# A change to a kernel

A Trainium2 kernel in raw Bass. Each change is traced through the code before it is run; then its result is given, and at the end why.

## The inputs

From the reference program:

~~~python
D_MODEL = 1024
BATCH = 1
SEQ = 512
DEPTH = 1
EPS = 1e-6
CHUNK = 128
SSD_INNER = D_MODEL
SSD_HEADDIM = 64
SSD_HEADS = SSD_INNER // SSD_HEADDIM
SSD_GROUPS = 2
SSD_STATE = 128
SSD_CONV = 4
SSD_CONV_DIM = SSD_INNER + 2 * SSD_GROUPS * SSD_STATE
LRU_WIDTH = D_MODEL
LRU_BLOCKS = 4
LRU_BLOCK = LRU_WIDTH // LRU_BLOCKS
LRU_CONV = 4
LRU_C = 8.0
RET_HEADS = 4
RET_QK_DIM = D_MODEL // (2 * RET_HEADS)
RET_V_DIM = D_MODEL // RET_HEADS
RET_WIDTH = RET_HEADS * RET_V_DIM
ROPE_BASE = 10000.0
FFN_DIM = 3 * D_MODEL
FFN_CONV = 3
N_BRANCHES = 3
IN_SPLITS = (SSD_INNER, SSD_CONV_DIM, SSD_HEADS, LRU_WIDTH, LRU_WIDTH,
             RET_HEADS * RET_QK_DIM, RET_HEADS * RET_QK_DIM, RET_WIDTH, RET_WIDTH,
             N_BRANCHES * D_MODEL)
IN_PROJ_DIM = sum(IN_SPLITS)
DEPTH_2 = 2
N_A_LAYERS = DEPTH_2 // 2
N_B_LAYERS = DEPTH_2 - N_A_LAYERS
D_FF = 2816
FFN_HALF = 0.5
MEM_TOKENS = 256
MEM_HEADS = 4
MEM_HEAD_DIM = 64
MEM_WIDTH = MEM_HEADS * MEM_HEAD_DIM
def setup_inputs(seed=0):
    out = dict(first_inputs(seed))
    for name, value in second_inputs(seed + 1).items():
        if name != "x":
            out[name + "_2"] = value
    return out
def setup_inputs(seed=0):
    import zlib
    import numpy as np
    out = dict(_drawn_inputs(seed))
    spreads = {}
    factors = {'ssd_conv_b': 2.708,
     'ssd_norm': 3.94,
     'lru_b_a': 8.0,
     'lru_b_i': 8.0,
     'norm_ffn': 2.726,
     'ffn_conv_b': 3.8,
     'mem_norm_g_2': 8.0,
     'g_mem_q_2': 8.0,
     'g_mem_k_2': 8.0,
     'g_q_lora_2': 8.0,
     'g_q_nope_2': 8.0,
     'g_q_rope_2': 8.0,
     'kv_norm_g_2': 8.0,
     'g_ckv_2': 8.0,
     'g_k_nope_2': 8.0,
     'g_k_rope_2': 8.0}
    for name, (base, spread) in spreads.items():
        noise = np.random.default_rng([zlib.crc32(name.encode()), seed]).standard_normal(out[name].shape)
        drawn = base * np.exp(spread * noise) if base else spread * noise
        out[name] = __import__('jax').numpy.asarray(drawn.astype(out[name].dtype))
    for name, factor in factors.items():
        out[name] = (out[name] * factor).astype(out[name].dtype)
    return out
~~~

## The kernel

This version passes the check below. Parts that the changes do not touch are left out, as marked.

~~~python
from contextlib import ExitStack
import numpy as np
import concourse.bass as bass
from concourse import mybir
F32 = mybir.dt.float32
F32R = mybir.dt.float32r
I32 = mybir.dt.int32
ALU = mybir.AluOpType
ACT = mybir.ActivationFunctionType
AX = mybir.AxisListType
P = 128
S = 512
D = 1024
DT = D // P
CH = S // P
EPS = 1e-6
KB = 8
RAW, HL = 4, 4
# ... lines 19 to 21 left out
H = S // 2
KH = KB // 2
# ... lines 24 to 50 left out
        self.n, self.t, self.s, self.panels, self.tiles, self.units = n, t, s, panels, tiles, units
def schedule():
    out, n, t, s = {}, 0, 0, 0
    for name, panels, tiles, units in STAGES:
# ... lines 55 to 57 left out
ST, PANELS = schedule()
# ... lines 59 to 62 left out
UNITS = F2
# ... lines 64 to 116 left out
        first = P * (self.chunks * (k % self.per) + e)
# ... lines 118 to 122 left out
    def columns(self, k, side, which, e=None):
# ... lines 124 to 145 left out
def build(nc, A, out):
    with ExitStack() as ctx:
        def sb(stack, name, shape, dt=F32):
            return stack.enter_context(nc.sbuf_tensor(name, shape, dt))
        def sem(name):
            return ctx.enter_context(nc.semaphore(name))
        with ExitStack() as landing:
            raw = sb(landing, "raw", [P, RAW, KB * P])
        w_lo = sb(ctx, "w_lo", [P, RAW, KB * P], F32R)
        w_hi = sb(ctx, "w_hi", [P, HL, KB * P], F32R)
        with ExitStack() as landing:
            gated_x = sb(landing, "gated_x", [P, 2 * DT, S])
        with ExitStack() as landing:
            gated_x_low = sb(landing, "gated_x_low", [P, 2 * DT, S], F32R)
        h_hi = sb(ctx, "h_hi", [P, DT, S], F32R)
        h_lo = sb(ctx, "h_lo", [P, DT, S], F32R)
        x = sb(ctx, "x", [P, DT, S])
        stage = sb(ctx, "stage", [P, 2, S])
        tmp = sb(ctx, "tmp", [P, 4, S])
        with ExitStack() as landing:
            cpad_low = sb(landing, "cpad_low", [P, 2, S + 4], F32R)
        cpad = sb(ctx, "cpad", [P, 2, S + 4])
# ... lines 168 to 220 left out
        with ExitStack() as two:
# ... lines 222 to 225 left out
            with ExitStack() as m:
                region = sb(m, "region", [P, 6 * DT, S])
# ... lines 228 to 310 left out
        left, right = slice(0, H), slice(H, S)
        RAW_OF = {"b11": 0, "b21": 1, "t1": 2, "t3": 3, "c": 4, "t2": 5, "t4": 6}
        HIGH_OF = {"b11": 0, "b21": 1, "t1": 2, "t2": 3, "c": 4, "t3": 5, "t4": 6}
        class HalfProducts:
# ... lines 315 to 318 left out
            def nth(self, u, i=None):
                return at(self.base + u, i, 2)
# ... lines 321 to 328 left out
            def unit_low(self, kind, p):
                return self.low[p][RAW_OF[kind]]
            def unit_high(self, kind):
                place = 2 * self.after.n + HIGH_OF[kind]
                return w_hi[:, place // 2 % HL, S * (place % 2):S * (place % 2) + S]
            def high_b(self):
                return w_hi[:, self.after.n % HL].rearrange("p (a n) -> p a n", n=S)
# ... lines 336 to 341 stand in the diff
                return self.gated[u] if i is None else pick(self.room, u, i, 2)
        tiles_of = lambda buf, first=0, last=None: [buf[:, j] for j in range(first, last or buf.shape[1])]
        thirds = lambda *bufs: [r[:].rearrange("p k n -> p (k n)")[:, S * j:S * j + S] for r in bufs for j in range(3 * KH // 2)]
        def places(hi, lo, rsv_hi, rsv_lo):
            return [(hi[:, k], lo[:, k], hi[:, KH + k], lo[:, KH + k], rsv_hi[:, k, 0:S], rsv_lo[:, k, 0:S],
                     rsv_hi[:, k, S:S + H], rsv_lo[:, k, S:S + H]) for k in range(KH)]
# ... lines 348 to 350 left out
        X_OF = {"a11": (0, left), "s3": (0, right), "a12": (2, left), "a22": (2, right), "r1": (4, left), "s2": (4, right),
                "v4": (6, slice(0, H))}
        in_region = lambda *js: [region[:, j] for j in js]
        low_in_region = lambda *js: [region_low[:, j] for j in js]
        def vcol(name, c, i=None, step=0):
            return col(vec, VCOL[name] + c, i, step)
# ... lines 357 to 369 stand in the diff
                             (tiles_of(pairs_a), tiles_of(pairs_b) + tiles_of(pairs_c)),
# ... lines 371 to 374 left out
        fourth_gated = (*range(3, 15), *range(25, 33), 44, 45)
# ... lines 376 to 385 stand in the diff
        SQUARED_AT = (0, 2, 3, DT + 3)
        latent_rms, x_square = region[:, 41], region[:, 47]
        last = HalfProducts(3, 1, norm_gain(5), rstd[:], ST["wo1"], ST["s1b_out"], places(last_hi, last_lo, last_rsv_hi, last_rsv_lo),
                            (tiles_of(last_pairs, 0, 7), tiles_of(last_pairs, 7)),
                            (tiles_of(last_pairs_low, 0, 7), tiles_of(last_pairs_low, 7)),
                            (last_pairs[:, 0:2], last_pairs[:, 7:9]), gated_x, 7, tiles_of(gated_x) + tiles_of(gated_c) + tiles_of(gated_d),
# ... lines 392 to 413 left out
        w_loaded = [sem(f"w_loaded{r}") for r in range(RAW)]
# ... lines 415 to 421 left out
        panel_done = sem("panel_done")
# ... lines 423 to 489 left out
        c_low = sem("c_low")
# ... lines 491 to 494 left out
        p2_done = sem("p2_done")
        p3_done = sem("p3_done")
# ... lines 497 to 500 left out
        c11_taken = sem("c11_taken")
        c12_taken = sem("c12_taken")
# ... lines 503 to 516 left out
        x_high = sem("x_high")
        x_low = sem("x_low")
# ... lines 519 to 594 left out
        def _(sp):
            wst = A["wstream"]
            sp.dma_start(vec[:, 0:DT], A["vec"][:, 0:DT]).then_inc(gain_loaded, 16)
            sp.dma_start(raw[:, 0], wst[0]).then_inc(w_loaded[0], 16)
            for j in range(DT // 2):
                sp.dma_start(x[:, 2 * j:2 * j + 2], A["x"][:, 2 * j:2 * j + 2]).then_inc(x_loaded[j], 16)
            sp.dma_start(raw[:, 1], wst[1]).then_inc(w_loaded[1], 16)
            sp.dma_start(mats[:, 0:2], A["mats"][:, 0:2]).then_inc(ones_loaded, 16)
            sp.dma_start(mats[:, 2:], A["mats"][:, 2:]).then_inc(const_loaded, 16)
            sp.dma_start(vec[:, DT:], A["vec"][:, DT:]).then_inc(const_loaded, 16)
            for n in range(2, RAW):
                sp.dma_start(raw[:, n], wst[n]).then_inc(w_loaded[n], 16)
            def load(n, i=None):
                sp.wait_ge(panel_done, at(n + 1, i, RAW))
                src = wst[n + RAW] if i is None else wst[bass.ds(i * RAW + (n + RAW), 1)].rearrange("a p n -> (a p) n")
                sp.dma_start(raw[:, n % RAW], src).then_inc(w_loaded[n % RAW], 16)
            def loads(first, last):
                rounds = (last - first) // RAW
                if rounds > 1:
                    with sp.Fori(0, rounds) as i:
                        for n in range(first, first + RAW):
                            load(n, i)
                    first += rounds * RAW
                for n in range(first, last):
                    load(n)
            def unit_load(f, u, i=None, kinds=("t1", "b", "c", "t3")):
                p = u % 2
                src = A["pairs"][f.base + u] if i is None else A["pairs"][bass.ds(i * 2 + (f.base + u), 1)].rearrange("a p n -> (a p) n")
                later = i is not None
                if "t1" in kinds:
                    if later:
                        sp.wait_ge(p5_done, f.nth(u - 1, i))
                    half = slice(2 * S, 3 * S) if summed_on_chip(f, u, i) else slice(0, S)
                    sp.dma_start(f.unit_raw("t1", p), src[:, half]).then_inc(t1_loaded[p], 16)
                if "b" in kinds:
                    if later:
                        sp.wait_ge(p2_done, f.nth(u - 1, i))
                    sp.dma_start(f.raw_b[p], src[:, 0:2 * S].rearrange("p (a n) -> p a n", n=S)).then_inc(b_loaded[p], 16)
                if "c" in kinds:
                    if later:
                        sp.wait_ge(p3_done, f.nth(u - 1, i))
                    sp.dma_start(f.unit_raw("c", p), src[:, 3 * S:4 * S]).then_inc(c_loaded[p], 16)
                if "t3" in kinds:
                    if later:
                        sp.wait_ge(p7_done, f.nth(u - 1, i))
                    sp.dma_start(f.unit_raw("t3", p), src[:, 2 * S:3 * S]).then_inc(t3_loaded[p], 16)
            def other_units(f):
                with sp.Fori(0, (UNITS - 2) // 2) as i:
# ... lines 643 to 650 stand in the diff
            other_units(first)
            loads(ST["s0a_out"].n, ST["mem0"].n + 4)
            unit_load(third, 0)
            loads(ST["mem0"].n + 4, ST["conv"].n + 3)
            unit_load(third, 1)
            loads(ST["conv"].n + 3, ST["s0b_out"].n)
            other_units(third)
# ... lines 658 to 666 stand in the diff
            loads(st.n + 23, ST["s1a_out0"].n)
            other_units(fourth)
            loads(ST["s1a_out0"].n, ST["wo1"].n)
            sp.wait_ge(mla_pairs.scored, mla_pairs.count(mla_pairs.steps - 1, 1))
            unit_load(last, 0)
            unit_load(last, 1)
            loads(ST["wo1"].n, ST["s1b_out"].n)
            other_units(last)
            loads(ST["s1b_out"].n, PANELS - RAW)
            for t in range(DT):
                sp.wait_ge(posted, ST["s1b_out"].s + t + 1)
                sp.dma_start(out[:, t], x[:, t]).then_inc(out_stored, 16)
            sp.wait_ge(out_stored, 16 * DT)
        @block.gpsimd
        def _(pool):
            def split_run(run):
                first, last = POOL_RUNS[run]
                def one(n, i=None):
                    pool.wait_ge(hi_ready, at(n + 1, i, RAW))
# ... lines 686 to 719 left out
            def unit_sums(f, u, i=None):
                p = u % 2
                src = A["pairs"][f.base + u] if i is None else A["pairs"][bass.ds(i * 2 + (f.base + u), 1)].rearrange("a p n -> (a p) n")
                if not summed_on_chip(f, u, i):
                    pool.wait_ge(t1_loaded[p], f.landed(u, i))
                    pool.dma_start(f.unit_raw("t1", p), src[:, 2 * S:3 * S], accum_op=ALU.add).then_inc(t1_summed[p], 16)
                pool.wait_ge(t3_loaded[p], f.landed(u, i))
                pool.dma_start(f.unit_raw("t3", p), src[:, 3 * S:4 * S], accum_op=ALU.add).then_inc(t3_summed[p], 16)
# ... lines 728 to 734 left out
            pool.wait_ge(posted, ST["s0a_out"].s + 8)
# ... lines 736 to 741 left out
            pool.wait_ge(p4_done, fourth.nth(UNITS))
# ... lines 743 to 753 left out
        def _(pe):
# ... lines 755 to 768 left out
            def tile_part(n, t, hi, lo, part, parts, ktiles, i=None, nstep=0, tstep=0, ready=None, cols=S, more=None,
# ... lines 770 to 776 left out
                ks = order or range(part * KB, min(part * KB + KB, ktiles))
# ... lines 778 to 827 left out
            def late_sum(two=False):
                late[0] += DT
                norm_sum(tile_squared, late[0], tiles=0)
                if two:
                    nc.tensor.matmul(ps[:, AUX + 1], ONES, spare[:, 0], start=True, stop=True).then_inc(ss_done, 1)
# ... lines 833 to 1049 left out
            for half in range(2):
                for part in range(4):
# ... lines 1052 to 1064 left out
                    mm.then_inc(panel_done, 1)
# ... lines 1066 to 1116 left out
            gemm("f1_in", h_hi, h_lo, new_x("wo"), in_second=late_sum)
            gemm("f1_out", mid1_hi, mid1_lo, (posted, lambda k: ST["f1_in"].s + k + 1), F1)
            def memory_turned(v_in, j, ready):
                pe.wait_ge(*ready)
                dst = aux_tile()
                for c in range(MEM // P):
# ... lines 1123 to 1131 stand in the diff
                        x1, x0 = f.x_rooms[k][room][:, cols], f.x_rooms[k][room + 1][:, cols]
                        start = first and k == 0
                        nc.tensor.matmul(dst, w1, x1, start=start, stop=False, skip_group_check=not first)
                        nc.tensor.matmul(dst, w1, x0, start=False, stop=False, skip_group_check=not first)
                        mm = nc.tensor.matmul(dst, w0, x1, start=False, stop=k == KH - 1, skip_group_check=not first)
                    return mm
                Z1, Z2, Z3 = range(3)
                def fourth(u, i=None):
# ... lines 1140 to 1154 stand in the diff
                def unit(u, i=None):
                    pe.wait_ge(b_low, f.nth_block(u, 1, i))
# ... lines 1157 to 1160 left out
                    half_products("b11", "a11", u, Z1, True).then_inc(p1_done, 1)
                    pe.wait_ge(t1_low, f.nth(u + 1, i))
# ... lines 1163 to 1170 stand in the diff
                    t, most, x0 = f.after.t, range(KH - 1), 4 * KH * f.index
                    wide = f.entry is not None
                    pe.wait_ge(b_low, f.nth_block(0, 2))
                    pe.wait_ge(drained, t - BANKS + 1)
                    pe.wait_ge(x_low, x0 + 4 * KH - (4 if wide else 3))
                    p1 = half_products("b11", "a11", 0, Z1, True, most if wide else range(KH))
                    if not wide:
                        p1.then_inc(p1_done, 1)
                    pe.wait_ge(drained, t - BANKS + 2)
                    half_products("b21", "a12", 0, Z3, True, most)
# ... lines 1181 to 1186 stand in the diff
                    pe.wait_ge(x_low, x0 + 4 * KH - 2)
                    half_products("b21", "a12", 0, Z3, True, (KH - 1,)).then_inc(p2_done, 1)
# ... lines 1189 to 1195 stand in the diff
                    for u in (2, 3):
                        unit(u, i)
                for u in range(2 + 2 * f.rounds, UNITS):
                    unit(u)
                pe.wait_ge(c21_taken, f.nth(UNITS - 1))
                gemm(out, f.gated_hi, f.gated_lo, (mid_split, lambda k: f.base + k + 1), F2, between=(KH, lambda: fourth(UNITS - 1)))
# ... lines 1202 to 1236 left out
            def middle(j):
                if j == 5:
                    first_values(1)
                if j < 6:
                    first_scores(j - 2)
                if 3 <= j < 7:
                    first_turned(j - 3, 0)
                if j == 7:
                    first_values(3)
# ... lines 1246 to 1252 left out
            seven_products(fourth, "s1a_out0")
# ... lines 1254 to 1257 left out
            small_tile(st.n + 2, st.t + 2, h_hi, h_lo)
# ... lines 1259 to 1268 stand in the diff
            hs[0] += DT
            st = ST["mla_in"]
            for j in range(5):
                tile_part(st.n + j, st.t + j, h_hi, h_lo, 0, 1, KB, ready=(h_ready, h_tile) if j == 0 else None)
                if j == 0:
                    late_sum()
            latent_sum(tmp[:, 0], ONES, 3)
            st = ST["ukv"]
            for g in range(3):
# ... lines 1278 to 1286 left out
                mm.then_inc(panel_done, 1)
# ... lines 1288 to 1300 left out
            def uq_gemm(g, between=None):
# ... lines 1302 to 1311 left out
                mm.then_inc(panel_done, 1)
# ... lines 1313 to 1413 left out
        def _(act):
# ... lines 1415 to 1645 left out
            def branch_gate(half):
                tiles = sg[:, 4 * half:4 * half + 4]
# ... lines 1648 to 1723 left out
            def seven_products(f):
                def half_high(kind, high, u, i=None):
                    nc.scalar.activation(f.unit_high(kind), f.unit_raw(kind, u % 2), ACT.Copy).then_inc(high, 1)
                def high_b(u, i=None):
                    act.wait_ge(b_loaded[u % 2], f.landed(u, i))
                    if u:
                        act.wait_ge(p2_done, f.nth(u, i))
                    else:
                        act.wait_ge(panel_done, f.after.n - 3)
                    nc.scalar.activation(f.high_b(), f.raw_b[u % 2], ACT.Copy).then_inc(b_high, 1)
# ... lines 1734 to 1750 left out
                def high_c(u, i=None):
                    act.wait_ge(c_loaded[u % 2], f.landed(u, i))
                    if u:
                        act.wait_ge(p3_done, f.nth(u, i))
                    else:
                        act.wait_ge(panel_done, f.after.n - 1)
                    half_high("c", c_high, u)
                def high_t3(u, i=None):
# ... lines 1759 to 1761 left out
                    else:
                        act.wait_ge(panel_done, f.after.n - 1)
                    half_high("t3", t3_high, u)
                def high_t4(u, i=None):
# ... lines 1766 to 1768 left out
                    else:
                        act.wait_ge(panel_done, f.after.n)
# ... lines 1771 to 1777 left out
                def halved(q):
                    k = q // 2
                    za_hi, _, _, _, rs_hi, _, v4_hi, _ = f.x_rooms[k]
                    if q % 2 == 0:
                        act.wait_ge(sums_made, 3 * (KH * f.index + k) + 1)
                        nc.scalar.activation(za_hi, f.z_room(q), ACT.Copy).then_inc(x_high, 1)
                        return
                    act.wait_ge(sums_made, 3 * (KH * f.index + k) + 2)
                    nc.scalar.activation(rs_hi, tmp[:, 2], ACT.Copy).then_inc(x_high, 1)
                    act.wait_ge(sums_made, 3 * (KH * f.index + k) + 3)
                    nc.scalar.activation(v4_hi, tmp[:, 3, left], ACT.Copy).then_inc(x_high, 1)
# ... lines 1789 to 1794 left out
                def gained(q, between=None):
                    c, k = PAIRED[q], q // 2
                    x_posted(q)
                    if f.entry is None and k:
                        act.wait_ge(x_low, 4 * (KH * f.index + k - 1) + 2)
# ... lines 1800 to 1810 left out
                def first_copied(u, i=None):
# ... lines 1812 to 1815 left out
                    elif u:
                        act.wait_ge(x_low, 4 * KH * (f.index + 1) - 2)
                    nc.scalar.activation(tmp[:, p, left], f.unit_bank(p, 0), ACT.Copy).then_inc(p1_copied, 1)
                def fifth_copied(u, i=None):
                    p = u % 2
                    act.wait_ge(p5_done, f.nth(u + 1, i))
                    nc.scalar.activation(stage[:, p, right], f.unit_bank(p, 1), ACT.Copy).then_inc(p5_copied, 1)
# ... lines 1823 to 1826 left out
                def beside_first(c, part):
# ... lines 1828 to 1832 left out
                    if (c, part) == (7, 1):
                        act.wait_ge(panel_done, f.after.n - 2)
# ... lines 1835 to 1844 left out
                def beside(c, part):
                    if (c, part) in ((5, 1), (6, 1)):
                        pair(c - 5)
                    if (c, part) == (7, 1):
                        act.wait_ge(panel_done, f.after.n - 2)
                        pair(2)
                        high_t1(0)
                    if (c, part) == (7, 2):
                        gained(6)
                        halved(6)
                        high_b(0)
                        high_t2(0)
                        high_c(0)
                def entered_by_columns():
                    for q in range(DT - 1):
# ... lines 1860 to 1881 stand in the diff
                    first_copied(0)
# ... lines 1883 to 1897 left out
                def unit(u, i=None):
# ... lines 1899 to 1901 left out
                    if u == 1:
                        act.wait_ge(p4_done, f.nth(1))
                        nc.scalar.activation(tmp[:, 0, right], f.unit_bank(0, 0), ACT.Copy).then_inc(c21_taken, 1)
# ... lines 1905 to 1925 left out
                def last_unit():
# ... lines 1927 to 1932 left out
                    act.wait_ge(p2_done, f.nth(UNITS))
                    high(f.after.n)
                    gated_high(3, 7)
                    act.wait_ge(p6_done, f.nth(UNITS))
                    high(f.after.n + 1)
                    gated_high(7, 9)
                    act.wait_ge(p7_done, f.nth(UNITS))
                def last_gates(c, part):
                    if c == part == 0:
                        gated_high(9, 18)
                        act.wait_ge(p4_done, f.nth(UNITS))
# ... lines 1944 to 1988 left out
            run_fourth("s1a_out0")
            act.wait_ge(sin_in, 2)
            nc.scalar.activation(rope2, rope2, ACT.Sin).then_inc(sin_done, 1)
# ... lines 1992 to 1998 stand in the diff
            gemm("s1a_out", to_stage("s1a_out"), parts=3, during=latent_roots)
# ... lines 2000 to 2009 left out
            for g in range(3):
                split(st.n + g + 1)
                if g == 0:
                    latent_root(acc[:], 3 * P)
                    act.wait_ge(side_loaded, 80)
                    act.wait_ge(panel_done, st.n)
# ... lines 2016 to 2019 left out
                for m in range(4):
# ... lines 2021 to 2023 left out
                    else:
                        act.wait_ge(panel_done, st.n + g + 1)
# ... lines 2026 to 2102 left out
        def _(dve):
# ... lines 2104 to 2614 left out
            def seven_products(f):
# ... lines 2616 to 2619 left out
                def low_b11(u, i=None):
                    dve.wait_ge(b_high, f.nth(u + 1, i))
                    v.tensor_tensor(f.unit_low("b11", u % 2), f.unit_raw("b11", u % 2), f.unit_high("b11").bitcast(F32), ALU.subtract)\
                        .then_inc(b_low, 1)
                def low_b21(u, i=None):
                    dve.wait_ge(t4_made, f.nth(u + 1, i))
                    v.tensor_tensor(f.unit_low("b21", u % 2), f.unit_raw("b21", u % 2), f.unit_high("b21").bitcast(F32), ALU.subtract)\
                        .then_inc(b_low, 1)
                def low_t1(u, i=None):
                    dve.wait_ge(t2_made, f.nth(u + 1, i))
                    half_low("t1", t1_high, t1_low, u, i)
# ... lines 2631 to 2637 left out
                def low_c(u, i=None):
                    dve.wait_ge(t2_made, f.nth(u + 1, i))
                    half_low("c", c_high, c_low, u, i)
                def sum_t1(u):
# ... lines 2642 to 2644 left out
                    v.tensor_tensor(f.unit_raw("t1", p), f.unit_raw("t1", p), f.unit_raw("b11", p), ALU.add).then_inc(t1_made, 1)
                def sum_t2(u, i=None):
                    p = u % 2
                    if summed_on_chip(f, u, i):
                        dve.wait_ge(t1_made, 1)
                    else:
                        dve.wait_ge(t1_summed[p], f.t1_landed(u, i))
                    dve.wait_ge(c_loaded[p], f.landed(u, i))
                    v.tensor_tensor(f.unit_raw("t2", p), f.unit_raw("t1", p), f.unit_raw("c", p), ALU.add).then_inc(t2_made, 1)
# ... lines 2654 to 2659 left out
                def halved_sums(q):
                    k = q // 2
                    dve.wait_ge(z_made, DT * f.index + q + 1)
                    if q % 2 == 0:
                        z = f.z_room(q)
                        v.tensor_tensor(z[:, right], z[:, left], z[:, right], ALU.subtract).then_inc(sums_made, 1)
                        return
                    z = f.z_room(q - 1)
                    dve.wait_ge(sums_made, 3 * (KH * f.index + k) + 1)
                    done(v.scalar_tensor_tensor(out=tmp[:, 2, right], in0=z[:, right], scalar=-1.0, in1=tmp[:, 1, right],
                                                op0=ALU.mult, op1=ALU.subtract))
                    v.tensor_tensor(tmp[:, 2, left], tmp[:, 2, right], z[:, left], ALU.add).then_inc(sums_made, 1)
                    v.tensor_tensor(tmp[:, 3, left], tmp[:, 2, right], tmp[:, 1, left], ALU.add).then_inc(sums_made, 1)
# ... lines 2673 to 2685 left out
                def sum_lows(k):
# ... lines 2687 to 2690 left out
                    v.tensor_tensor(v4_lo, tmp[:, 3, left], v4_hi.bitcast(F32), ALU.subtract).then_inc(x_low, 1)
# ... lines 2692 to 2714 left out
                def beside_first(c, part):
# ... lines 2716 to 2722 left out
                    if (c, part) == (7, 1):
                        dve.wait_ge(panel_done, f.after.n - 2)
# ... lines 2725 to 2727 left out
                        sum_t2(0)
                    if (c, part) == (7, 2):
# ... lines 2730 to 2738 stand in the diff
                    if (c, part) == (7, 1):
                        dve.wait_ge(panel_done, f.after.n - 2)
                        pair(2)
                        sum_t2(0)
                        low_t1(0)
                    if (c, part) == (7, 2):
                        halved_sums(6)
                        halved_lows(6)
# ... lines 2747 to 2752 stand in the diff
                        drained_tile(st.t + q)
                        xt = x[:, PAIRED[q]]
                        v.tensor_tensor(xt, xt, stage[:, (st.s + q) % 2], ALU.add).then_inc(posted, 1)
                        if q:
# ... lines 2757 to 2765 stand in the diff
                            squares_added(q - 1)
                        if 0 < q < DT - 1:
# ... lines 2768 to 2776 stand in the diff
                    halved_lows(DT - 1)
                def entered():
# ... lines 2779 to 2781 left out
                def first_left(u, i=None):
                    p = u % 2
                    dve.wait_ge(p1_copied, f.nth(u + 1, i))
                    dve.wait_ge(p2_done, f.nth(u + 1, i))
                    v.tensor_tensor(tmp[:, p, left], tmp[:, p, left], f.unit_bank(p, 2), ALU.add).then_inc(c11_taken, 1)
                def between_right(u, i=None):
                    p = u % 2
                    dve.wait_ge(p5_copied, f.nth(u + 1, i))
                    dve.wait_ge(p6_done, f.nth(u + 1, i))
                    v.tensor_tensor(stage[:, p, left], stage[:, p, right], f.unit_bank(p, 0), ALU.subtract).then_inc(e_taken, 1)
                def second_right(u, i=None):
                    p = u % 2
                    dve.wait_ge(p7_done, f.nth(u + 1, i))
                    v.tensor_tensor(stage[:, p, right], stage[:, p, right], f.unit_bank(p, 0), ALU.subtract).then_inc(c22_taken, 1)
                def first_right(u, i=None):
# ... lines 2797 to 2803 stand in the diff
                    v.tensor_tensor(tmp[:, p, left], tmp[:, p, left], f.rms[:, left], ALU.mult)
                def second_left(u, i=None):
                    p = u % 2
                    dve.wait_ge(p4_done, f.nth(u + 1, i))
                    v.tensor_tensor(tmp[:, p, right], f.unit_bank(p, 0), f.rms[:, right], ALU.mult).then_inc(c21_taken, 1)
                def unit_mid(u, i=None):
                    p = u % 2
                    dve.wait_ge(gate_done, f.nth(u + 1, i))
                    dve.wait_ge(c12_taken, f.nth(u + 1, i))
                    tile = f.gated_tile(u, i)
                    v.tensor_tensor(tile, tmp[:, p], stage[:, p], ALU.mult).then_inc(mid_made, 1)
                def unit(u, i=None):
# ... lines 2816 to 2834 left out
                    low_b11(u + 1, i)
                    low_t1(u + 1, i)
                    low_b21(u + 1, i)
                    low_t4(u, i)
# ... lines 2839 to 2845 stand in the diff
                    low_t3(0)
                    between_right(0)
                    low_b11(1)
                    if f.entry is None:
                        sum_t2(1)
                        sum_t4(1)
                    low_t1(1)
                    low_t4(0)
# ... lines 2854 to 2872 stand in the diff
                    unit(2)
# ... lines 2874 to 2885 left out
                def gated_low(first, last):
                    for k in range(first, last):
                        dve.wait_ge(mid_high, f.nth(k + 1))
                        v.tensor_tensor(f.gated_lo[:, k], f.gated_tile(k), f.gated_hi[:, k].bitcast(F32), ALU.subtract).then_inc(mid_split, 1)
                def last_unit():
                    u = UNITS - 1
                    second_right(u - 1)
                    first_right(u - 1)
                    low_t2(u)
                    low_c(u)
# ... lines 2896 to 2904 stand in the diff
                    low_t4(u)
                    gated_low(3, 7)
                    second_right(u)
                    first_right(u)
# ... lines 2909 to 2923 left out
            def unnormed(c, i):
                st, xt, final = ST["f1_out"], x[:, c], vcol("norm_final", c)
                z, square = (tmp[:, 0], tmp[:, 0]) if c == 6 else (tmp[:, 2], tmp[:, 3])
                v.tensor_tensor(xt, xt, stage[:, (st.s + c) % 2], ALU.add).then_inc(posted, 1)
# ... lines 2928 to 2957 left out
            def memory_drain(j):
                st = ST["mem0"]
                dve.wait_ge(panel_done, st.n + j + 1)
# ... lines 2961 to 3074 left out
            def kv_input(c, part):
# ... lines 3076 to 3080 left out
                dve.wait_ge(p4_done, fourth.nth(UNITS))
# ... lines 3082 to 3099 left out
            dve.wait_ge(panel_done, n + 1)
# ... lines 3101 to 3110 left out
            def latent_key(c, part):
# ... lines 3112 to 3114 left out
                    v.tensor_tensor(tmp[:, 0], tmp[:, 0], tmp[:, 1], ALU.add).then_inc(sq_ready, 1)
                    v.tensor_tensor(tmp[:, 2], krope[:, 0], krope[:, 0], ALU.mult).then_inc(sq_ready, 1)
# ... lines 3117 to 3129 stand in the diff
                    turn(krope[:, 0])
            x_gemm("s1a_out", fourth_rest_post, 0, parts=3, during=latent_key)
# ... lines 3132 to 3173 left out
            def memory_value(j):
                st = ST["uq"]
                t = st.t + MEM1_TILE[j]
                dve.wait_ge(panel_done, st.n + MEM1_PANEL[j] + 1)
# ... lines 3178 to 3231 left out
def wide(w, to=P):
# ... lines 3233 to 3239 left out
    part, o = {}, 0
    for name, n in names:
        part[name], o = w[:, o:o + n], o + n
# ... lines 3243 to 3304 left out
def kernel(**inputs):
    from concourse import bacc
    from concourse.bass_utils import run_bass_kernel_spmd
    I = {k: np.asarray(a) for k, a in inputs.items()}
# ... lines 3309 to 3312 left out
        I[name] = np.concatenate([I[name].reshape(-1), np.zeros(P - SSD_HEADS, np.float32)])
    for name in ("g_mem_q_2", "g_mem_k_2", "g_q_rope_2", "g_k_rope_2"):
        I[name] = np.repeat(I[name].reshape(-1, 1, 64), 2, 1)
    vecs = np.concatenate([I[name].reshape(n, P) for name, n in VECS]).T
    tiles = lambda a: a.reshape(a.shape[-2], DT, P).transpose(2, 1, 0)
# ... lines 3318 to 3329 left out
~~~

## The check

Each version is built for the chip and then run in the instruction-level simulator with its race detector on. The run must end, and the outputs must be finite and agree with the reference within bounds. A version can fail by a data race, a semaphore race, a deadlock, NaN or inf, wrong values, a read of memory that it has not written, or a refusal by the build. The simulator fills memory that was never written with NaN and refuses most reads of bytes that still belong to an earlier tile.

## Change 1, to the kernel above

~~~diff
--- before.py
+++ after.py
@@ -336,6 +336,9 @@
             def unit_bank(self, p, which):
                 t = self.after.t
                 return ps[:, ((t % BANKS, (t + 1) % BANKS, (t + 2) % BANKS), ((t + 3) % BANKS, AUX + 2, AUX + 3))[p][which], 0:H]
+            @property
+            def first_p3(self):
+                return self.unit_bank(1, 2)
             def z_room(self, q):
                 return z_room(q) if self.entry is None else z_room_turned(q)
             def gated_tile(self, u, i=None):
@@ -357,13 +360,18 @@
         norm_gain = lambda j: lambda c: vcol("norm_g_2", 8 * j + c)
         both_gains = small[:, 100:108]
         both, both_squares = region[:, 15], (region[:, 46], region[:, 47])
+        def low_slot(st):
+            k = 2 * (RAW + st.n % RAW)
+            return gated_x[:, k:k + 2], [gated_x[:, k], gated_x[:, k + 1]], [gated_x_low[:, k], gated_x_low[:, k + 1]]
+        first_b, first_b_raw, first_b_low = low_slot(ST["s0a_out"])
+        fourth_b, fourth_b_raw, fourth_b_low = low_slot(ST["s1a_out0"])
         first_gated = (*range(32, 48), *range(16, 22))
         first = HalfProducts(0, None, lambda c: both_gains[:, c:c + 1], both, ST["f1_out"], ST["s0a_out"],
                              entered_places(((cpad_low[:, 0, 4:], cpad_low[:, 1, 4:], spare_low[:, 1]), low_in_region(24, 25, 26),
                                              low_in_region(27, 28, 29), low_in_region(30, 31, 7))),
-                             (in_region(0, 1, 2, 3, 4, 5, 6), in_region(8, 9, 10, 11, 12, 13, 14)),
-                             (low_in_region(0, 1, 2, 3, 4, 5, 6), low_in_region(8, 9, 10, 11, 12, 13, 14)),
-                             (region[:, 0:2], region[:, 8:10]), region[:, 32:48], 7, in_region(*first_gated),
+                             (first_b_raw + in_region(2, 3, 4, 5, 6), in_region(8, 9, 10, 11, 12, 13, 14)),
+                             (first_b_low + low_in_region(2, 3, 4, 5, 6), low_in_region(8, 9, 10, 11, 12, 13, 14)),
+                             (first_b, region[:, 8:10]), region[:, 32:48], 7, in_region(*first_gated),
                              Parts(low_in_region(22, 23, *range(0, 7), *range(24, 32), 7, *range(8, 12))),
                              Parts(low_in_region(*first_gated)))
         third = HalfProducts(1, 0, norm_gain(2), rstd[:], ST["wo0"], ST["s0b_out"], places(h_hi, h_lo, rsv_hi, rsv_lo),
@@ -376,10 +384,10 @@
         fourth = HalfProducts(2, None, norm_gain(3), rstd[:], ST["s0b_out"], ST["s1a_out0"],
                               entered_places((low_in_region(0, 1, 2), (region_low[:, 43], spare_low[:, 1], cpad_low[:, 0, 4:]),
                                               low_in_region(18, 19, 20), low_in_region(21, 22, 23))),
-                              (in_region(33, 34) + [cpad[:, 1, 4:]] + in_region(35, 36, 15, 16), in_region(37, 38, 39, 40, 41, 42, 46)),
-                              (low_in_region(33, 34) + [cpad_low[:, 1, 4:]] + low_in_region(35, 36, 15, 16),
+                              (fourth_b_raw + [cpad[:, 1, 4:]] + in_region(35, 36, 15, 16), in_region(37, 38, 39, 40, 41, 42, 46)),
+                              (fourth_b_low + [cpad_low[:, 1, 4:]] + low_in_region(35, 36, 15, 16),
                                low_in_region(37, 38, 39, 40, 41, 42, 46)),
-                              (region[:, 33:35], region[:, 37:39]), region[:, 3:15], 5, in_region(*fourth_gated),
+                              (fourth_b, region[:, 37:39]), region[:, 3:15], 5, in_region(*fourth_gated),
                               Parts(low_in_region(17, 33, 34, 35, 36, 15, 16, 37, 38, 24, 47, *range(18, 24), 43)
                                     + [spare_low[:, 1]] + low_in_region(39, 40, 42)),
                               Parts(low_in_region(*fourth_gated)))
@@ -643,8 +651,10 @@
                     for u in (2, 3):
                         unit_load(f, u, i)
             st = ST["f1_out"]
-            loads(0, st.n + 22)
-            unit_load(first, 0)
+            loads(0, st.n + 21)
+            unit_load(first, 0, kinds=("b",))
+            loads(st.n + 21, st.n + 22)
+            unit_load(first, 0, kinds=("t1", "c", "t3"))
             loads(st.n + 22, st.n + 23)
             unit_load(first, 1)
             loads(st.n + 23, ST["s0a_out"].n)
@@ -658,9 +668,10 @@
             st = ST["s0b_out"]
             loads(st.n, st.n + 12)
             unit_load(fourth, 0, kinds=("t1",))
-            loads(st.n + 12, st.n + 22)
-            unit_load(fourth, 0, kinds=("c",))
-            unit_load(fourth, 0, kinds=("b", "t3"))
+            loads(st.n + 12, st.n + 21)
+            unit_load(fourth, 0, kinds=("b",))
+            loads(st.n + 21, st.n + 22)
+            unit_load(fourth, 0, kinds=("c", "t3"))
             unit_load(fourth, 1, kinds=("t1", "b"))
             loads(st.n + 22, st.n + 23)
             unit_load(fourth, 1, kinds=("c", "t3"))
@@ -1123,9 +1134,9 @@
                     mm = nc.tensor.transpose(dst[:, P * c:P * c + P], v_in[:, j, P * c:P * c + P], IDENT)
                 mm.then_inc(aux_done, 1)
             def seven_products(f, out):
-                def half_products(kind, x, u, which, first, ks=range(KH)):
+                def half_products(kind, x, u, which, first, ks=range(KH), dst=None):
                     room, cols = X_OF[x]
-                    dst = f.unit_bank(u % 2, which)
+                    dst = f.unit_bank(u % 2, which) if dst is None else dst
                     for k in ks:
                         sl = slice(P * k, P * k + P)
                         w1, w0 = f.unit_high(kind)[:, sl], f.unit_low(kind, u % 2)[:, sl]
@@ -1140,15 +1151,16 @@
                     pe.wait_ge(t4_low, f.nth(u + 1, i))
                     pe.wait_ge(c22_taken, f.nth(u + 1, i))
                     half_products("t4", "a22", u, Z1, False).then_inc(p4_done, 1)
-                def from_sixth(u, i=None, middle=None):
+                def from_sixth(u, i=None):
                     pe.wait_ge(t2_low, f.nth(u + 1, i))
                     pe.wait_ge(p1_copied, f.nth(u + 1, i))
                     half_products("t2", "s2", u, Z1, False).then_inc(p6_done, 1)
-                    pe.wait_ge(c_low, f.nth(u + 1, i))
-                    pe.wait_ge(c11_taken, f.nth(u + 1, i))
-                    half_products("c", "v4", u, Z3, True).then_inc(p3_done, 1)
-                    if middle:
-                        middle()
+                    if u:
+                        pe.wait_ge(c_low, f.nth(u + 1, i))
+                        pe.wait_ge(c11_taken, f.nth(u + 1, i))
+                        half_products("c", "v4", u, Z3, True).then_inc(p3_done, 1)
+                    else:
+                        late_sum(f is first)
                     pe.wait_ge(t3_low, f.nth(u + 1, i))
                     pe.wait_ge(e_taken, f.nth(u + 1, i))
                     half_products("t3", "s3", u, Z1, False).then_inc(p7_done, 1)
@@ -1163,8 +1175,7 @@
                     half_products("t1", "r1", u, Z2, True).then_inc(p5_done, 1)
                     fourth(u - 1, i)
                     pe.wait_ge(b_low, f.nth_block(u, 2, i))
-                    if u >= 2:
-                        pe.wait_ge(c12_taken, f.nth(u - 1, i))
+                    pe.wait_ge(c12_taken, f.nth(max(u - 1, 1), i))
                     half_products("b21", "a12", u, Z3, True).then_inc(p2_done, 1)
                     from_sixth(u, i)
                 def first_unit():
@@ -1181,6 +1192,8 @@
                     pe.wait_ge(t1_low, f.nth(1))
                     pe.wait_ge(drained, t - BANKS + 3)
                     half_products("t1", "r1", 0, Z2, True, most)
+                    pe.wait_ge(c_low, f.nth(1))
+                    half_products("c", "v4", 0, Z3, True, most, f.first_p3)
                     if wide:
                         pe.wait_ge(x_low, x0 + 4 * KH - 3)
                         half_products("b11", "a11", 0, Z1, True, (KH - 1,)).then_inc(p1_done, 1)
@@ -1189,7 +1202,8 @@
                     pe.wait_ge(x_low, x0 + 4 * KH - 1)
                     half_products("t1", "r1", 0, Z2, True, (KH - 1,)).then_inc(p5_done, 1)
                     pe.wait_ge(x_low, x0 + 4 * KH)
-                    from_sixth(0, middle=lambda: late_sum(f is first))
+                    half_products("c", "v4", 0, Z3, True, (KH - 1,), f.first_p3).then_inc(p3_done, 1)
+                    from_sixth(0)
                 first_unit()
                 unit(1)
                 with pe.Fori(0, f.rounds) as i:
@@ -1259,10 +1273,10 @@
             def turn(tile):
                 nc.tensor.matmul(aux_tile(), mat["half_turn"], tile, start=True, stop=True).then_inc(aux_done, 1)
             def latent_key(c, part):
-                if (c, part) == (0, 1):
+                if (c, part) == (0, 2):
                     latent_sum(tmp[:, 0], ONES, 1)
                     latent_sum(tmp[:, 2], mat["ones64"], 2)
-                if (c, part) == (2, 1):
+                if (c, part) == (2, 2):
                     pe.wait_ge(krope_normed, 1)
                     turn(krope[:, 0])
             gemm("s1a_out", fourth.gated_hi, fourth.gated_lo, ktiles=F2, during=latent_key)
@@ -1860,22 +1874,22 @@
                         drain(st.n + q, st.t + q, stage_slot(st.s + q))
                         if q < DT - 2:
                             split(st.n + q + 1)
-                        else:
-                            high_b(0)
                         if q % 2:
                             halved(q - 1)
                         gained(q)
+                        if q == DT - 3:
+                            high_b(0)
                         squared(q)
                         if q and q % 2 == 0:
                             halved(q - 1)
                     high_t1(0)
                     high_t2(0)
+                    high_c(0)
                     q = DT - 1
                     drain(st.n + q, st.t + q, stage_slot(st.s + q))
                     gained(q, lambda: halved(q - 1))
                     halved(q)
                     first_copied(0)
-                    high_c(0)
                 def entered():
                     gained(DT - 1)
                     halved(DT - 1)
@@ -1992,7 +2006,7 @@
             for j in range(3):
                 split(ST["ckv"].n + j + 1)
             def latent_roots(c, part):
-                if (c, part) == (0, 2):
+                if (c, part) == (1, 0):
                     latent_root(latent_rms, 2 * P)
                     latent_root(tmp[:, 1], 64)
                     aux[0] += 1
@@ -2730,9 +2744,10 @@
                         halved_sums(6)
                         halved_lows(6)
                         sum_t4(0)
-                        low_t1(0)
                         low_b11(0)
                         low_b21(0)
+                        low_t1(0)
+                        low_c(0)
                 def beside(c, part):
                     if (c, part) in ((5, 1), (6, 1)):
                         pair(c - 5)
@@ -2747,6 +2762,7 @@
                         sum_t4(0)
                         low_b11(0)
                         low_b21(0)
+                        low_c(0)
                 def entered_by_columns():
                     split(st.n + 1)
                     for q in range(DT):
@@ -2757,9 +2773,6 @@
                             halved_sums(q - 1)
                         if q < DT - 2:
                             split(st.n + q + 2)
-                        elif q == DT - 2:
-                            low_b11(0)
-                            low_b21(0)
                         if q in (1, 3):
                             sum_t2(q // 2)
                         if 0 < q < DT - 2:
@@ -2768,9 +2781,13 @@
                             halved_lows(q - 1)
                         if q in (1, 3):
                             sum_t4(q // 2)
+                        if q == DT - 3:
+                            low_b11(0)
+                            low_b21(0)
                         if q == DT - 2:
                             squares_added(q - 1)
                             low_t1(0)
+                            low_c(0)
                     low_t2(0)
                     halved_sums(DT - 1)
                     halved_lows(DT - 2)
@@ -2797,7 +2814,8 @@
                     p = u % 2
                     dve.wait_ge(e_taken, f.nth(u + 1, i))
                     dve.wait_ge(p3_done, f.nth(u + 1, i))
-                    v.tensor_tensor(stage[:, p, left], stage[:, p, left], f.unit_bank(p, 2), ALU.add).then_inc(c12_taken, 1)
+                    third_product = f.unit_bank(p, 2) if u else f.first_p3
+                    v.tensor_tensor(stage[:, p, left], stage[:, p, left], third_product, ALU.add).then_inc(c12_taken, 1)
                 def left_scaled(u, i=None):
                     p = u % 2
                     dve.wait_ge(c11_taken, f.nth(u + 1, i))
@@ -2839,7 +2857,6 @@
                 def all_units():
                     entered() if f.entry is None else entered_by_columns()
                     first_left(0)
-                    low_c(0)
                     if f.entry is not None:
                         squares_added(DT - 2)
                     both_squares_added() if f is first else squares_added(DT - 1)
@@ -2854,19 +2871,19 @@
                     second_right(0)
                     if f is first:
                         both_mean()
+                    first_right(0)
                     low_b21(1)
-                    first_right(0)
                     low_t2(1)
                     low_c(1)
                     dve.wait_ge(rms_done, norms[0] + 1)
                     norms[0] += 1
                     done(v.reciprocal(f.rms[:, left], f.rms[:, left]))
-                    sum_t2(2)
                     low_t3(1)
                     first_left(1)
                     left_scaled(1)
+                    sum_t2(2)
+                    between_right(1)
                     sum_t4(2)
-                    between_right(1)
                     low_b11(2)
                     low_t1(2)
                     done(v.reciprocal(f.rms[:, right], f.rms[:, right]))
@@ -2896,9 +2913,9 @@
                     gated_low(0, 1)
                     second_left(u - 1)
                     low_t3(u)
-                    gated_low(1, 3)
                     first_left(u)
                     left_scaled(u)
+                    gated_low(1, 3)
                     between_right(u)
                     unit_mid(u - 1)
                     split(f.after.n)
@@ -3117,13 +3134,13 @@
                 if c == 0 and part:
                     latent_input(2 * part - 2)
                     latent_input(2 * part - 1)
-                if (c, part) == (1, 0):
+                if (c, part) == (1, 1):
                     latent_reciprocal(latent_rms, 1)
-                if (c, part) == (1, 1):
+                if (c, part) == (1, 2):
                     latent_reciprocal(tmp[:, 1], 2)
-                if (c, part) == (1, 2):
+                if (c, part) == (2, 0):
                     latent_norm(tmp[:, 1], [krope[:, 0]], [vcol("g_k_rope_2", 0)], krope_normed)
-                if (c, part) == (2, 0):
+                if (c, part) == (2, 1):
                     latent_norm(latent_rms, [ckv[:, 0], ckv[:, 1]], [vcol("g_ckv_2", 0), vcol("g_ckv_2", 1)])
                 if (c, part) == (3, 1):
                     dve.wait_ge(sin_done, 1)
~~~

### Trace

1. The hunks in order.
 - `first_p3` names `unit_bank(1, 2)`, columns 0:H of PSUM bank AUX+3.
 - `low_slot(st)` gives pair k, k+1 with k = 2*(RAW + st.n % RAW) in `gated_x`/`gated_x_low`. The parity-0 `b11`/`b21` raw and low rooms of `first` and `fourth` move there from region 0,1 and 33,34.
 - SP: `unit_load(first, 0, kinds=("b",))` after `loads(0, st.n + 21)`; likewise for `fourth`.
 - PE: `half_products` gains `dst`; `from_sixth` runs product 3 only for u > 0, else `late_sum`; unit's `c12_taken` wait becomes unconditional; `first_unit` issues product 3 early into `first_p3`.
 - PE, ACT and DVE latent steps move one part later.
 - ACT: `high_b(0)` and `high_c(0)` move earlier.
 - DVE: `low_c(0)` moves earlier, `low_b11`/`low_b21` move, `first_right` reads `first_p3` for u = 0, and several unit steps are reordered.

2. Slot arithmetic. `raw` is [P, 4, 1024] fp32, 16 KiB per partition, and `w_lo` follows at the same size. `gated_x` is [P, 16, 512] fp32, 32 KiB, declared in a `landing` stack that has closed. The `raw` landing closes before `w_lo` is allocated, so `w_lo` overlays `raw`. `w_hi` follows at 16 KiB. The `gated_x` landing opens after `w_hi`, so it begins after `w_hi` and overlays `gated_x_low`, `h_hi` and `h_lo`.

3. The last point needs checking: does `gated_x` lie over `h_hi`/`h_lo`? `h_hi` is [P, 8, 512], 16 KiB, and `h_lo` is the same. So gated_x tiles 0..7 are `h_hi` and 8..15 are `h_lo`. With k = 2*(4 + n % 4), the pair is in 8..15, so the new rooms are two tiles of `h_lo`: the k-tiles 2*(n % 4) and the next one.

4. Is `h_lo` free when SP loads b of unit 0? For `first`, the stage before is `f1_out`, whose operands are `mid1_hi, mid1_lo`, not `h`. The last reader of `h_lo` before it is `f1_in`, and `loads(0, st.n + 21)` ends with a wait on `panel_done` of panel st.n + 21 - RAW... In `load(n)`, `wait_ge(panel_done, n + 1)` is with n = st.n + 20, hence 21 panels of `f1_out`. All of `f1_in` is done by then on PE's in-order stream. That closes the DMA write against `h_lo` reads by PE.

5. For `fourth`, the preceding stage is `s0b_out`, fed by `third.gated_hi/gated_lo`, with `third` using `places(h_hi, h_lo, rsv_hi, rsv_lo)` as x operands. Units of `third` finish before the gemm of `s0b_out`, except `between=(KH, lambda: fourth(UNITS - 1))`, inside its first tile. The wait at `loads(st.n + 12, st.n + 21)` reaches `panel_done` st.n + 21, past that. The PE readers of `h_lo` are finished.

6. Does a slot-dependent name matter? The function uses `st.n % RAW`, the number of the ring slot, and the name `low_slot` suggests `w_lo`. The weight low ring `w_lo` has RAW slots of 2 tiles (1024 = 2*512). The slot of panel st.n in a 16-tile overlay with RAW*2 = 8 tiles of `raw` first would be tiles 2*(RAW + n % RAW) if `gated_x` began at w_lo with `w_hi` behind it. By the printed stack, however, the landing opened after `w_hi` was entered into ctx. The layout depends on whether the allocator is a stack: `raw` being entered into a `landing` stack that closes before `w_lo` supports it.

7. Correction candidate: is the room shared with anything written in between? Who writes `h_hi`/`h_lo` during `f1_out` or `s0b_out`? For `first`, x comes by `entered_places` in cpad, spare and region, so no half operand is in `h`. The normed x goes to `za_hi` etc. in those rooms. A later h writer is the post of `s0a_out`, after the seven products. Parity-0 units load b into the room up to unit UNITS - 2; the last reads are DVE `low_b21`, and PE's read of `unit_low("b21")` up to p2. The memory stage `mem0` follows the `s0a_out` gemm, whose post writes x and then h.

8. Does the high ring also touch it? `high_b` writes `w_hi[:, self.after.n % HL]`, with HL = 4, and `unit_high` uses place 2*after.n + 0 or 1, the same slot. After.n is the index of the first panel of `s0a_out`, the same `st.n` passed to `low_slot`. That explains the name: low rooms are indexed alike. It does not alter bytes.

9. Could `gated_x` for `last` conflict? `last` uses `gated_x` as its gated room much later. `first_gated` is region tiles. The old places region 0, 1 were also part of `first`'s `gated_hi` Parts through `range(0, 7)`; those writes come by `gated_high(3, 7)` after `p2_done` of UNITS and remain valid, since the rooms now hold nothing. The replaced `fourth` rooms 33 and 34 likewise.

10. ACT `high_b(0)` waits `panel_done, f.after.n - 3` before writing slot after.n % 4 of `w_hi`. Panel after.n - 4 used that slot, so 4 panels back, count after.n - 3. In `entered_by_columns`, `high_b(0)` now stands at q == DT - 3 = 5, after `split(st.n + 6)` and `gained(5)`. The local st.n counts are column panels. If `f.after.n - 3` is the count after panel after.n - 4, with DT = 8 columns and three parts each (24 panels), after.n = st.n + 24 there and after.n - 4 = st.n + 20. On ACT, `split(st.n + q + 1)` for q 0..5 makes the highs of panels up to st.n + 7, so st there is an 8-panel stage and after.n = st.n + 8. Then `high_b(0)` needs panel st.n + 4 done, count st.n + 5; ACT at q = 5 has drained tile 5, so it is met.

11. That step describes `wide` stages: `f.entry is not None` is `third` and `last` with 8 panels. `high_c(0)` waits `panel_done, after.n - 1`, i.e. panel st.n + 6 done. It now stands before `drain(st.n + 7)`, after q = 6 was drained. No cycle: PE's panel 6 depends on the high and the low of panel st.n + 6, issued at q = 4. Panel 7's high is issued at q = 5 by `split(st.n + 6)`; at q = 6 there is no split. The index q + 1 = 6 at q = 5 is the last. Panel 7 must be split as well on DVE, which has `split(st.n + 1)` before its loop and `split(st.n + q + 2)` for q < 6, reaching st.n + 7. Both engines' old conditions are unchanged.

12. DVE in `entered_by_columns`: `low_b11(0)` at q == 5 waits `b_high`, ACT's q = 5 after `gained(5)`. `gained(5)` waits `x_posted(5)` and `x_low` only for entry None. DVE posts x at q = 5 earlier in the same trip, so ACT can proceed. `halved(4)` on ACT at q = 5 needs `sums_made` of `halved_sums(4)`, which DVE issues in q = 5 before `low_b11`. `low_b21(0)` waits `t4_made` 1, from `sum_t4(0)` at q = 1. No cycle appears.

13. `low_t1(0)` at q == 6 waits `t1_high` (ACT after the loop, before drain 7). ACT in trip 6 runs `squared(6)` and `halved(5)`, where `halved(5)` needs `sums_made` from `halved_sums(5)` in DVE trip 6, printed before. `low_c(0)` waits `t2_made` 1 and `c_high`: ACT's `high_c(0)` waits `panel_done` after.n - 1, satisfied by PE panel 6. PE panel 6's bank needs `drained` from old tiles only.

14. `low_c` writes low room `unit_low("c", 0)`, index 4 of low[0], and the raw room is overlaid by its low. `half_low("c")` overwrites raw c, which `sum_t2` reads; `low_c` waits `t2_made` as well as `c_high`, and `sum_t2(0)` precedes it in order. For `beside`, `sum_t2(0)` precedes `low_c(0)`. For c, `t4` uses other rooms. Is `c` high's bank free? Same wait as before.

15. PE `first_unit`: product 3 goes to `first_p3`, AUX + 3, with `start` at k = 0, k in range(3), then k = 3 in a later call with `start = first and k == 0` False, accumulating. Bank AUX+3 is bank (1, Z3). Between the calls, products go to banks t, t+1, t+2. `late_sum(two)` uses AUX + 1 and the AUX tile; `norm_sum` is omitted. Do others use AUX+2, AUX+3 during the entry phase? In the preceding gemms `aux_tile()` may rotate over AUX banks, but unit 1 opened AUX+3 as Z3 just after in the passing code without a wait for p2(1) at u = 1. With `first_p3` earlier by a few products, only norm sums lie between.

16. Old unit 1 product 2 writes AUX+3; now it waits `c12_taken` for `f.nth(max(0, 1))` = nth(1), unit 0's `first_right`. DVE must issue `first_right(0)` before needing p2(1). DVE order: `second_right(0)`, `both_mean`, `first_right(0)`, `low_b21(1)`. PE `unit(1)` needs `b_low` nth_block(1,2) after. `first_right(0)` needs `e_taken` and `p3_done`, early. `first_left(1)`, needing p2_done, comes later. Unit 2: max(1,1) gives nth(1) again, where the old u >= 2 waited nth(1) too. Inside the loop with i, the values agree.

17. Waits on the early product: `c_low` nth(1), no `drained`. x operand "v4" of k = 0..2 at room 6: `x_low` reaching x0 + 4*KH - 3 or -4 covers k < 3 wholly (12 of 16). The last k waits x0 + 16. `from_sixth(0)` is then preceded by x_low 16, which covers s2 and s3.

18. PE now needs `c_low(0)` before p1, p2 and p5 are finished. For entry None, `beside` issues `high_c(0)` and `low_c(0)` at (7, 2), before the tile-drain work. `high_c` waits `panel_done` after.n - 1, a panel PE runs before its `first_unit`. `beside_first` places `low_c(0)` likewise; ACT's `high_c` there is omitted, though the former `low_c(0)` needed it as well. ACT's `high_t1` precedes; no wait on a product lies before.

19. DVE reorder late: `sum_t2(2)` after `left_scaled(1)`. It needs t1_summed and c loads for unit 2: c load waits p3_done nth(1), met. `sum_t2(2)` writes t2 raw parity 0 after p6(0). `first_left(1)` waits p2_done(2), which PE reaches after `c12_taken(1)` and `low_b21(1)`. Both precede it.

20. Latent moves: `latent_sum` at (0, 2), roots at (1, 0), reciprocals (1, 1) and (1, 2), norms (2, 0) and (2, 1), `turn` at (2, 2). The order is preserved, and PE's `krope_normed` wait at (2, 2) follows DVE's (2, 0). DVE's squares at (0, 0), counted in `sq_ready`, feed PE's sum at (0, 2), and nothing DVE needs there comes from panel (0, 2).

21. The riskiest access is the b load into tiles of `gated_x`. It is covered for PE by `panel_done` at st.n + 21, though DVE's last writes of `h_lo` precede PE's reads by `h_ready`. The early AUX+3 write is closed by the `c12_taken` wait before unit 1. The forecast is a pass, with the omitted aux and layout lines the remaining doubt.

Verdict before the run: it passes the check (chance of passing: 70 in 100).

### Result

The version failed with a data race.

~~~text
RaceCondition: Single-core race (core 0)
WRITE(h_lo) without proper synchronization with prior op WRITE(gated_x) that updates b_loaded0 to 16, but this WRITE only waited on b_loaded0 >= 0. The prior op is SDMA packets on HWDGE queue of SP (qSPDynamicHW) engines 0,1,2,3,4,5,6,7,8,9,10,11,12,13,14,15 (#202 on engine 0).
Prior Instruction I-115 :  SP DMACopy out=[dt.float32@gated_x_set+5120:[[8192, 128], [1, 1024]]] in=[dt.float32@in_pairs_set:[[2048, 128], [1, 1024]]] queue=qSPDynamicHW mode=Copy oob_is_err=True cce_op=AluOpType.bypass single_packet=False ant_dge_precooked=True  update:S[b_loaded0]+=16
Current Instruction I-19851 : DVE TensorTensor wait:S[x_high]>=9 out=[dt.float32r@h_lo_set+1024:[[4096, 128], [1, 512]]] in=[dt.float32@tmp_set:[[2048, 128], [1, 512]], dt.float32@h_hi_set+1024:[[4096, 128], [1, 512]]] op=AluOpType.subtract  update:S[x_low]++1
~~~

## Trying a fix

SP's DMA with `b_loaded0` is `first`'s unit 0 b load. It writes `gated_x_set+5120`, tiles 10 and 11; `gated_x` overlays `h_hi` then `h_lo`, so these are `h_lo` tiles 2 and 3. DVE writes `h_lo_set+1024`, tile 2, after `x_high>=9`, the first high of k = 2. The subtraction from `h_hi` tile 2, counted in `x_low`, shows that `entered_places` likely puts the A operands in `h_hi` and `h_lo`; step 7 denied that. No wait orders the writes, and one would still let them overwrite each other. `low_slot` set this off. Every `h_lo` tile likely holds an operand, so b needs another room. The old regions are known free only at their old load points; both `first` and `fourth` need them and those points back.

~~~diff
--- before.py
+++ after.py
@@ -361,16 +361,11 @@
         both_gains = small[:, 100:108]
         both, both_squares = region[:, 15], (region[:, 46], region[:, 47])
-        def low_slot(st):
-            k = 2 * (RAW + st.n % RAW)
-            return gated_x[:, k:k + 2], [gated_x[:, k], gated_x[:, k + 1]], [gated_x_low[:, k], gated_x_low[:, k + 1]]
-        first_b, first_b_raw, first_b_low = low_slot(ST["s0a_out"])
-        fourth_b, fourth_b_raw, fourth_b_low = low_slot(ST["s1a_out0"])
         first_gated = (*range(32, 48), *range(16, 22))
         first = HalfProducts(0, None, lambda c: both_gains[:, c:c + 1], both, ST["f1_out"], ST["s0a_out"],
                              entered_places(((cpad_low[:, 0, 4:], cpad_low[:, 1, 4:], spare_low[:, 1]), low_in_region(24, 25, 26),
                                              low_in_region(27, 28, 29), low_in_region(30, 31, 7))),
-                             (first_b_raw + in_region(2, 3, 4, 5, 6), in_region(8, 9, 10, 11, 12, 13, 14)),
-                             (first_b_low + low_in_region(2, 3, 4, 5, 6), low_in_region(8, 9, 10, 11, 12, 13, 14)),
-                             (first_b, region[:, 8:10]), region[:, 32:48], 7, in_region(*first_gated),
+                             (in_region(0, 1, 2, 3, 4, 5, 6), in_region(8, 9, 10, 11, 12, 13, 14)),
+                             (low_in_region(0, 1, 2, 3, 4, 5, 6), low_in_region(8, 9, 10, 11, 12, 13, 14)),
+                             (region[:, 0:2], region[:, 8:10]), region[:, 32:48], 7, in_region(*first_gated),
                              Parts(low_in_region(22, 23, *range(0, 7), *range(24, 32), 7, *range(8, 12))),
                              Parts(low_in_region(*first_gated)))
@@ -385,8 +380,8 @@
                               entered_places((low_in_region(0, 1, 2), (region_low[:, 43], spare_low[:, 1], cpad_low[:, 0, 4:]),
                                               low_in_region(18, 19, 20), low_in_region(21, 22, 23))),
-                              (fourth_b_raw + [cpad[:, 1, 4:]] + in_region(35, 36, 15, 16), in_region(37, 38, 39, 40, 41, 42, 46)),
-                              (fourth_b_low + [cpad_low[:, 1, 4:]] + low_in_region(35, 36, 15, 16),
+                              (in_region(33, 34) + [cpad[:, 1, 4:]] + in_region(35, 36, 15, 16), in_region(37, 38, 39, 40, 41, 42, 46)),
+                              (low_in_region(33, 34) + [cpad_low[:, 1, 4:]] + low_in_region(35, 36, 15, 16),
                                low_in_region(37, 38, 39, 40, 41, 42, 46)),
-                              (fourth_b, region[:, 37:39]), region[:, 3:15], 5, in_region(*fourth_gated),
+                              (region[:, 33:35], region[:, 37:39]), region[:, 3:15], 5, in_region(*fourth_gated),
                               Parts(low_in_region(17, 33, 34, 35, 36, 15, 16, 37, 38, 24, 47, *range(18, 24), 43)
                                     + [spare_low[:, 1]] + low_in_region(39, 40, 42)),
@@ -652,8 +647,6 @@
                         unit_load(f, u, i)
             st = ST["f1_out"]
-            loads(0, st.n + 21)
-            unit_load(first, 0, kinds=("b",))
-            loads(st.n + 21, st.n + 22)
-            unit_load(first, 0, kinds=("t1", "c", "t3"))
+            loads(0, st.n + 22)
+            unit_load(first, 0)
             loads(st.n + 22, st.n + 23)
             unit_load(first, 1)
@@ -669,8 +662,7 @@
             loads(st.n, st.n + 12)
             unit_load(fourth, 0, kinds=("t1",))
-            loads(st.n + 12, st.n + 21)
-            unit_load(fourth, 0, kinds=("b",))
-            loads(st.n + 21, st.n + 22)
-            unit_load(fourth, 0, kinds=("c", "t3"))
+            loads(st.n + 12, st.n + 22)
+            unit_load(fourth, 0, kinds=("c",))
+            unit_load(fourth, 0, kinds=("b", "t3"))
             unit_load(fourth, 1, kinds=("t1", "b"))
             loads(st.n + 22, st.n + 23)
~~~

The b pairs return to region 0, 1 and 33, 34 and to the load points of the passing version, so no load touches `h_lo` while the operands stand there. The early product 3 in `first_p3`, the `c_low` order and the latent moves stay. Their waits on b are unchanged in count, and no cycle appears. What remains is a second fault that this race hid: another user of bank AUX+3 before `first_unit`, or the shifted latent steps, both partly in lines left out. Chance of passing: 77 in 100.

The patched version passed the check.

The run bears out that the shared bytes were the fault, and the patch cures it: the b pairs lie apart from `h_lo` again. The patched version was not run on a chip. It gives up the moved rooms and the early b loads, but keeps the early product 3 and the reorderings. No run tested either of those, or the `fourth` hunks, alone. "Every `h_lo` tile likely holds an operand" guesses at the left-out body of `entered_places`. An early load would need a pair of tiles shown to be free by then. One wording of the try is wrong: the DVE instruction in the message takes `h_hi` tile 2 from `tmp`, so it does not subtract from `h_hi`.

## Why change 1 failed

A room in an overlay is free only while no other view of its bytes is in use, and a wait cannot make one room hold two live values. The rule comes from the message and the code. Before the change, region tiles 0, 1 and 33, 34 kept b apart from `h_lo`. A chip would be harmed too (not run): `low_b11` and `low_b21` write weight lows over x lows that later products read, whatever the timing.

The trace in hindsight. Step 7 failed: "x comes by `entered_places` in cpad, spare and region, so no half operand is in `h`". It took the printed arguments for all the rooms. `X_OF` names rooms 0, 2, 4 and 6, each read together with the next, and `places` returns eight entries per k. Per k that is four tiles for both operands high and low, two for rs and one for v4: 28 tiles against 12 named. The missing 16 are as many as `h_hi` and `h_lo` hold together.

Steps 2 and 3 placed the overlay as the message has it, though step 6 then doubted it. Step 4 cleared only PE's reads from `f1_in`, not DVE's new writes of x lows beside `f1_out`. Step 5 looked only at `third`'s use of h. `fourth` also uses `entered_places` with 12 tiles, so the same fault is likely there (not run alone), and the patched version moves both rooms back. Step 21's "last writes of `h_lo` precede PE's reads by `h_ready`" has the same gap, and names the wrong semaphore: for `first` it is `posted`, on which `f1_in` waits by `new_x("wo")`.

Step 9 gave the writes into the old rooms to `gated_high(3, 7)`. If `Parts` counts its list in order, region 0 is entry 2 of `first` and 33, 34 are entries 1 and 2 of `fourth`, outside that range; this has no part in the failure.

Step 10 first guessed 24 column panels, then dropped it for 8. Step 18 counts p1 among the products not finished at the `c_low` wait; that holds for `third` and `last` only, since with `wide` False p1 is issued whole before that wait. Neither has a part in the failure.

To carry over. When a change parks data in an aliased buffer, count the tiles the neighbouring operands need against the tiles named for them, and list later writers and readers of those bytes on every engine, not only past readers on PE.
